# Depthwise convolution: the fourth channel group's 31 taps moved from VectorE to GPSIMD, with a scratch row, a new semaphore and changed waits

A Trainium2 kernel in raw Bass, reviewed for correctness before it was run.

## The reference

~~~python
import jax, jax.numpy as jnp
from jax import lax
import numpy as np
D_MODEL = 1024
BATCH = 1
SEQ = 512
DEPTH = 1
RWKV_WIDTH = 512
HEAD_DIM = 64
N_HEADS = RWKV_WIDTH // HEAD_DIM
CONV_WIDTH = D_MODEL - RWKV_WIDTH
CONV_KERNEL = 31
CONV_PAD = CONV_KERNEL // 2
DECAY_LORA = 64
ICLR_LORA = 64
GATE_LORA = 160
N_DIR = 2
D_FF = 2816
LN_EPS = 1e-5
GN_EPS = 64e-5
NORM_EPS = 1e-12
DEEPNORM_ALPHA = (2.0 * DEPTH) ** 0.25
DEEPNORM_BETA = (8.0 * DEPTH) ** -0.25
SHIFT_COLS = 3 * RWKV_WIDTH + N_DIR * DECAY_LORA + N_DIR * ICLR_LORA + GATE_LORA
IN_COLS = SHIFT_COLS + 2 * CONV_WIDTH
RWKV_SPLITS = (RWKV_WIDTH, 2 * RWKV_WIDTH, 3 * RWKV_WIDTH,
               3 * RWKV_WIDTH + N_DIR * DECAY_LORA,
               3 * RWKV_WIDTH + N_DIR * DECAY_LORA + N_DIR * ICLR_LORA)
kernel_name = "hybrid_rwkv7_conformer_conv_deepnorm_encoder"
def layer_norm(x, g, b, eps=LN_EPS):
    xf = x.astype(jnp.float32)
    mu = jnp.mean(xf, axis=-1, keepdims=True)
    var = jnp.mean(jnp.square(xf - mu), axis=-1, keepdims=True)
    return ((xf - mu) * lax.rsqrt(var + eps) * g + b).astype(x.dtype)
def swiglu_ffn(x, w_in, w_out):
    gate, up = jnp.split(x @ w_in, 2, axis=-1)
    return (jax.nn.silu(gate) * up) @ w_out
def centred_shift(p, mu_prev, mu_next):
    zero = jnp.zeros_like(p[:, :1])
    prev = jnp.concatenate([zero, p[:, :-1]], axis=1)
    nxt = jnp.concatenate([p[:, 1:], zero], axis=1)
    return p + mu_prev * (prev - p) + mu_next * (nxt - p)
def heads(z):
    return z.reshape(*z.shape[:-1], N_HEADS, HEAD_DIM)
def wkv7_bidir_scan(r, w, k, v, kk, a):
    def prep(z):
        z = jnp.stack([z[0], jnp.flip(z[1], axis=1)])
        return jnp.moveaxis(z, 2, 0)
    def both(z):
        return prep(jnp.stack([z, z]))
    xs = (both(r), prep(w), prep(k), both(v), both(kk), prep(a))
    def step(S, inp):
        rt, wt, kt, vt, kkt, at = inp
        sa = jnp.einsum('dbhij,dbhj->dbhi', S, -kkt)
        S = (S * wt[..., None, :] + sa[..., :, None] * (kkt * at)[..., None, :]
             + vt[..., :, None] * kt[..., None, :])
        y = jnp.einsum('dbhij,dbhj->dbhi', S, rt)
        return S, y
    b = r.shape[0]
    s0 = jnp.zeros((N_DIR, b, N_HEADS, HEAD_DIM, HEAD_DIM), jnp.float32)
    _, ys = lax.scan(step, s0, xs)
    y = ys[:, 0] + jnp.flip(ys[:, 1], axis=0)
    return jnp.moveaxis(y, 0, 1)
def rwkv7_mixer(ps, w0, w2, a0, a2, g2, k_k, k_a, r_k, lnx_g, lnx_b):
    ps = ps.astype(jnp.float32)
    bsz, t = ps.shape[0], ps.shape[1]
    r, k, v, wd, ad, gd = jnp.split(ps, RWKV_SPLITS, axis=-1)
    wd = wd.reshape(bsz, t, N_DIR, DECAY_LORA)
    ad = ad.reshape(bsz, t, N_DIR, ICLR_LORA)
    lw = jnp.einsum('btdr,drc->dbtc', jnp.tanh(wd), w2) + w0[:, None, None, :]
    decay = jnp.exp(-jnp.exp(-jax.nn.softplus(-lw) - 0.5))
    a = jax.nn.sigmoid(jnp.einsum('btdr,drc->dbtc', ad, a2) + a0[:, None, None, :])
    g = jax.nn.sigmoid(gd) @ g2
    kk = heads(k * k_k)
    kk = kk / jnp.maximum(jnp.linalg.norm(kk, axis=-1, keepdims=True), NORM_EPS)
    kd = k[None] * (1.0 + (a - 1.0) * k_a)
    rh, vh, kdh = heads(r), heads(v), heads(kd)
    y = wkv7_bidir_scan(rh, heads(decay), kdh, vh, kk, heads(a))
    mu = jnp.mean(y, axis=-1, keepdims=True)
    var = jnp.mean(jnp.square(y - mu), axis=-1, keepdims=True)
    yn = ((y - mu) * lax.rsqrt(var + GN_EPS)).reshape(bsz, t, RWKV_WIDTH) * lnx_g + lnx_b
    bonus = jnp.sum(rh[None] * kdh * r_k, axis=(0, -1))[..., None] * vh
    return (yn + bonus.reshape(bsz, t, RWKV_WIDTH)) * g
def conformer_conv(pc, dw, db, ln_g, ln_b):
    u = pc[..., :CONV_WIDTH] * jax.nn.sigmoid(pc[..., CONV_WIDTH:])
    y = lax.conv_general_dilated(u, dw[:, None, :].astype(u.dtype), window_strides=(1,),
                                 padding=[(CONV_PAD, CONV_PAD)],
                                 dimension_numbers=('NWC', 'WIO', 'NWC'),
                                 feature_group_count=CONV_WIDTH) + db
    return jax.nn.silu(layer_norm(y, ln_g, ln_b))
def setup_inputs(seed: int = 0) -> dict:
    key = jax.random.key(seed)
    ks = jax.random.split(key, 32)
    L, D, C = DEPTH, D_MODEL, RWKV_WIDTH
    f32 = jnp.float32
    def nrm(k, shape, scale):
        return jax.random.normal(k, shape, f32) * scale
    col_scale = jnp.ones((IN_COLS,), f32).at[2 * C:3 * C].set(DEEPNORM_BETA)
    return {
        "x": nrm(ks[0], (BATCH, SEQ, D), 1.0),
        "ffn1_w_in": nrm(ks[1], (L, D, 2 * D_FF), D ** -0.5 * DEEPNORM_BETA),
        "ffn1_w_out": nrm(ks[2], (L, D_FF, D), D_FF ** -0.5 * DEEPNORM_BETA),
        "w_in": nrm(ks[3], (L, D, IN_COLS), D ** -0.5) * col_scale,
        "mu_prev": jax.random.uniform(ks[4], (L, SHIFT_COLS), f32, 0.0, 0.4),
        "mu_next": jax.random.uniform(ks[5], (L, SHIFT_COLS), f32, 0.0, 0.4),
        "w0": jax.random.uniform(ks[6], (L, N_DIR, C), f32, -3.0, 1.0),
        "w2": nrm(ks[7], (L, N_DIR, DECAY_LORA, C), 0.1 * DECAY_LORA ** -0.5),
        "a0": nrm(ks[8], (L, N_DIR, C), 0.1),
        "a2": nrm(ks[9], (L, N_DIR, ICLR_LORA, C), 0.5 * ICLR_LORA ** -0.5),
        "g2": nrm(ks[10], (L, GATE_LORA, C), GATE_LORA ** -0.5),
        "k_k": 0.85 + nrm(ks[11], (L, C), 0.05),
        "k_a": 1.0 + nrm(ks[12], (L, C), 0.05),
        "r_k": nrm(ks[13], (L, N_HEADS, HEAD_DIM), 0.1),
        "lnx_g": 1.0 + nrm(ks[14], (L, C), 0.05),
        "lnx_b": nrm(ks[15], (L, C), 0.02),
        "conv_dw": nrm(ks[16], (L, CONV_KERNEL, CONV_WIDTH), CONV_KERNEL ** -0.5),
        "conv_b": nrm(ks[17], (L, CONV_WIDTH), 0.02),
        "conv_ln_g": 1.0 + nrm(ks[18], (L, CONV_WIDTH), 0.05),
        "conv_ln_b": nrm(ks[19], (L, CONV_WIDTH), 0.02),
        "w_out": nrm(ks[20], (L, D, D), D ** -0.5 * DEEPNORM_BETA),
        "ffn2_w_in": nrm(ks[21], (L, D, 2 * D_FF), D ** -0.5 * DEEPNORM_BETA),
        "ffn2_w_out": nrm(ks[22], (L, D_FF, D), D_FF ** -0.5 * DEEPNORM_BETA),
        "ln1_g": 1.0 + nrm(ks[23], (L, D), 0.05),
        "ln1_b": nrm(ks[24], (L, D), 0.02),
        "ln2_g": 1.0 + nrm(ks[25], (L, D), 0.05),
        "ln2_b": nrm(ks[26], (L, D), 0.02),
        "ln3_g": 1.0 + nrm(ks[27], (L, D), 0.05),
        "ln3_b": nrm(ks[28], (L, D), 0.02),
    }
def reference(x, ffn1_w_in, ffn1_w_out, w_in, mu_prev, mu_next, w0, w2, a0, a2, g2,
              k_k, k_a, r_k, lnx_g, lnx_b, conv_dw, conv_b, conv_ln_g, conv_ln_b, w_out,
              ffn2_w_in, ffn2_w_out, ln1_g, ln1_b, ln2_g, ln2_b, ln3_g, ln3_b):
    for l in range(DEPTH):
        x = layer_norm(DEEPNORM_ALPHA * x + 0.5 * swiglu_ffn(x, ffn1_w_in[l], ffn1_w_out[l]),
                       ln1_g[l], ln1_b[l])
        p = x @ w_in[l]
        ps = centred_shift(p[..., :SHIFT_COLS], mu_prev[l], mu_next[l])
        y_rwkv = rwkv7_mixer(ps, w0[l], w2[l], a0[l], a2[l], g2[l], k_k[l], k_a[l],
                             r_k[l], lnx_g[l], lnx_b[l]).astype(x.dtype)
        y_conv = conformer_conv(p[..., SHIFT_COLS:], conv_dw[l], conv_b[l],
                                conv_ln_g[l], conv_ln_b[l])
        mix = jnp.concatenate([y_rwkv, y_conv], axis=-1) @ w_out[l]
        x = layer_norm(DEEPNORM_ALPHA * x + mix, ln2_g[l], ln2_b[l])
        x = layer_norm(DEEPNORM_ALPHA * x + 0.5 * swiglu_ffn(x, ffn2_w_in[l], ffn2_w_out[l]),
                       ln3_g[l], ln3_b[l])
    return x
_drawn_inputs = setup_inputs
def setup_inputs(seed=0):
    import zlib
    import numpy as np
    out = dict(_drawn_inputs(seed))
    spreads = {}
    factors = {'w2': 8.0,
     'a0': 7.607,
     'k_k': 40.363,
     'k_a': 5.566,
     'lnx_g': 6.515,
     'lnx_b': 31.796,
     'conv_b': 7.473,
     'conv_ln_g': 4.959,
     'conv_ln_b': 23.633,
     'ln2_b': 2.805,
     'ln3_b': 2.741}
    for name, (base, spread) in spreads.items():
        noise = np.random.default_rng([zlib.crc32(name.encode()), seed]).standard_normal(out[name].shape)
        drawn = base * np.exp(spread * noise) if base else spread * noise
        out[name] = __import__('jax').numpy.asarray(drawn.astype(out[name].dtype))
    for name, factor in factors.items():
        out[name] = (out[name] * factor).astype(out[name].dtype)
    return out
~~~

## The kernel before

This version passed the check below.

Parts that the change does not touch are left out, as marked.

~~~python
from contextlib import ExitStack
import math
import concourse.bass as bass
from concourse import mybir
F32 = mybir.dt.float32
F32R = mybir.dt.float32r
F16 = mybir.dt.float16
U8 = mybir.dt.uint8
ALU = mybir.AluOpType
ACT = mybir.ActivationFunctionType
P = 128
SEQ = 512
D_MODEL = 1024
D_FF = 2816
WIDTH = 512
HEAD = 64
TAPS = 31
PAD = TAPS // 2
KT = D_MODEL // P
FT = D_FF // P
JT = WIDTH // P
CHUNK = 128
NC = SEQ // CHUNK
MID = CHUNK // 2 - 1
LEVELS = 7
ALPHA = 2.0 ** 0.25
LN_EPS = 1e-5
GN_EPS = 64e-5
NORM_EPS = 1e-12
KAPPA = math.exp(-0.5)
PROJ = [("wd", 0), ("ad", 0)] + [("k", j) for j in range(JT)] + [("gd", 0), ("gd", 1)]
PROJ += [("r", j) for j in range(JT)] + [("v", j) for j in range(JT)]
PROJ += [(w, j) for j in range(JT) for w in ("conv_gate", "conv_value")]
PROJ_BANKS = 4
FIRST_K = PROJ.index(("k", 0))
RATES_AT = (9,12,15,19)
LAST_PART_AT = (11,14,18,22)
FFN1_IN = 0
FFN1_OUT = FFN1_IN + 2 * FT
PROJ_IN = FFN1_OUT + FT
MIX_OUT = PROJ_IN + len(PROJ)
FFN2_IN = MIX_OUT + KT
FFN2_OUT = FFN2_IN + 2 * FT
N_ITEMS = FFN2_OUT + FT
def param_columns():
    at, col = {}, 0
    for name, n in (("ln1_g", KT), ("ln1_b", KT), ("ln2_g", KT), ("ln2_b", KT), ("ln3_g", KT), ("ln3_b", KT),
# ... lines 48 to 50 left out
        at[name] = col
        col += n
    return at, col
PAR, N_PAR = param_columns()
MU = {("r", j): j for j in range(4)} | {("k", j): 4 + j for j in range(4)} | {("v", j): 8 + j for j in range(4)}
MU |= {("wd", 0): 12, ("ad", 0): 13, ("gd", 0): 14, ("gd", 1): 15}
def encoder_block(nc, x_t, weights, params, lora, gate_tail, ident_c, head_ones_c, tri_c, level_c, out_t):
    spill = nc.dram_tensor("x1_spill", (P, KT * SEQ), F32, kind="Internal").ap()
    with ExitStack() as ctx:
        def sb(name, cols, dt=F32):
            return ctx.enter_context(nc.sbuf_tensor(name, [P, cols], dt))
        def sem(name):
            return ctx.enter_context(nc.semaphore(name))
        par = sb("par", N_PAR)
        own = sb("own", 16 + JT)
        ident = sb("ident", P)
# ... lines 67 to 75 left out
        def at(name, offset, cols, dt=F32):
            return nc.alloc_sbuf_tensor_at(name, [P, cols], dt, offset=base + offset)
        raw = [at(f"w_raw{s}", 4096 * s, 1024) for s in range(2)]
        w_hi = [at(f"w_hi{s}", 8192 + 4096 * s, 1024, F32R) for s in range(2)]
# ... lines 80 to 93 left out
        ULEN = SEQ + 2 * PAD
# ... lines 95 to 100 left out
        v_t = at("v_t", 147456, JT * SEQ)
        u_t = at("u_t", 155648, JT * ULEN)
        wag_t = at("wag_t", 164352, 4 * SEQ)
        lora_s = at("lora_s", 172544, 4 * 512)
        tmp = at("tmp", 180736, 10 * SEQ)
        fac = at("fac", 201216, 2 * JT * (NC - 1))
        tt_i = at("tt_i", 8192, 2 * 4 * P, F16)
        at_r = at("at_r", 10240, 2 * 4 * P, F16)
        x_i = at("x_i", 12288, 2 * 4 * P, F16)
        y_i = at("y_i", 14336, 2 * 4 * P, F16)
        r_i = at("r_i", 16384, 2 * 4 * P, F16)
        x_f = at("x_f", 20480, 2 * 4 * P)
        a_t = at("a_t", 24576, 2 * 2 * 4 * 512)
        inv = at("inv", 57344, 2 * 2 * 4 * P)
        y_t = at("y_t", 65536, JT * SEQ)
        b_tok = at("b_tok", 77824, 4 * P)
        k_tok = at("k_tok", 79872, 4 * P)
        state = at("state", 164352, 8 * P)
        s_new = at("s_new", 172544, 4 * P)
        v_tok = at("v_tok", 180736, NC * WIDTH)
        conv_t = at("conv_t", 188928, JT * SEQ)
        w_c = at("w_c", 197120, 8 * HEAD)
        u_c = at("u_c", 199168, 8 * HEAD)
        cn_std = at("cn_std_t", 131072, 2 * SEQ)
        cn_t = at("cn_t", 135168, JT * SEQ)
        conv_lo = at("conv_lo", 188928, JT * SEQ, F32R)
        gate_t = at("gate_t", 155648, JT * SEQ)
        gn_sq_t = at("gn_sq_t", 81920, JT * SEQ)
        gn_std_t = at("gn_std_t", 98304, JT * SEQ)
        assert base + 201312 <= nc.sbuf_usable_end, (base, nc.sbuf_usable_end)
        ps = [ctx.enter_context(nc.psum_tensor(f"bank{i}", [P, 512], F32)) for i in range(8)]
        def ch(t, j, n=1):
            return t[:, j * SEQ:(j + n) * SEQ]
        def col(name, j=0):
            return par[:, PAR[name] + j:PAR[name] + j + 1]
        consts_loaded = sem("consts_loaded")
        x_loaded = [sem(f"x_loaded{k}") for k in range(KT // 2)]
        lora_loaded = sem("lora_loaded")
# ... lines 139 to 146 left out
        h_ready = sem("h_ready")
        x_high = sem("x_high")
        x_low = sem("x_low")
        ln_in = sem("ln_in")
        ln_sum = sem("ln_sum")
        ln_centered = sem("ln_centered")
        ln_squared = sem("ln_squared")
        ln_var = sem("ln_var")
        ln_std = sem("ln_std")
        ln_rstd = sem("ln_rstd")
        ln_norm = sem("ln_norm")
        ln_out = sem("ln_out")
        ones_set = sem("ones_set")
        eps_set = sem("eps_set")
        own_set = sem("own_set")
        diag_set = sem("diag_set")
        sums_done = sem("sums_done")
        pads_set = sem("pads_set")
        spilled = sem("spilled")
        reloaded = sem("reloaded")
        proj_free = [sem(f"proj_free{b}") for b in range(PROJ_BANKS)]
        proj_part = sem("proj_part")
        vec = sem("vec")
        act_own = sem("act_own")
        tile_done = sem("tile_done")
        conv_done = sem("conv_done")
        cn_sum, cn_cent, cn_sq, cn_var, cn_root, cn_norm, cn_z, cn_sig, conv_out = (
            sem(n) for n in ("cn_sum", "cn_cent", "cn_sq", "cn_var", "cn_root", "cn_norm", "cn_z", "cn_sig", "conv_out"))
        kk_in, kk_sq, kk_ss, kk_norm, kk_ready = (sem(n) for n in ("kk_in", "kk_sq", "kk_ss", "kk_norm", "kk_ready"))
        act_in, lora_mm, lora_act, gate_mm, gate_out = (
            sem(n) for n in ("act_in", "lora_mm", "lora_act", "gate_mm", "gate_out"))
        cum_ready, exp_ready, mult_ready, prep_done, fac_in, fac_ready = (
            sem(n) for n in ("cum_ready", "exp_ready", "mult_ready", "prep_done", "fac_in", "fac_ready"))
        bonus_in, bonus_mm, bonus_out, vtok_mm, vtok_out = (
            sem(n) for n in ("bonus_in", "bonus_mm", "bonus_out", "vtok_mm", "vtok_out"))
        prod_mm, ring_free, prod_out = sem("prod_mm"), [sem("ring_free0"), sem("ring_free1")], sem("prod_out")
        at_ready, xf_ready, nw_mm, r_ready, z_mm, in_mm, inv_ready = (
# ... lines 184 to 196 left out
        for i in range(len(turns) + 1):
            stages = [(what, i, m) for m in range(LEVELS) for what in ("ax", "xy")] + [("residual", i), ("second", i),
                                                                                      ("inverse", i)]
            fill = [("w", i - 1), ("u", i - 1), ("tokens", i - 1)] + [("y", i - 1, p) for p in range(4)] \
                if i else [("values", j) for j in range(JT)] + [("bonus", j) for j in range(JT - 1)]
            ahead = [("product", i + 1, p) for p in range(8)] if i + 1 < len(turns) else [("nothing",)] * 8
            fill += ahead[:2] + [("state", i - 1) if i else ("bonus", JT - 1)] + ahead[2:] + [("nothing",)]
            if i == len(turns) - 1:
                side = [[("conv_sum",)], [], [("conv_var",)], [], [("conv_root", 0), ("conv_root", 1)],
# ... lines 206 to 213 left out
            elif i == len(turns):
# ... lines 215 to 220 left out
                schedule += [("mix_weights", k) for k in range(4, KT + 2)]
            else:
                for before, stage in zip(fill, stages):
                    schedule += [before, stage]
                    if stage == ("ax", i, LEVELS - 1):
                        schedule += [("operand", i + 1, 0)]
                    if stage[0] == "inverse":
                        schedule += [("operand", i + 1, 1)]
        ring_use, uses = {}, 0
        for what, *which in schedule:
            count = {"product": 1, "conv_sum": 1, "conv_var": 1, "gate": 1, "head_sum": 1, "head_var": 1}.get(what, 0)
            if what == "tokens" and turns[which[0]][0] < NC - 1:
                count = 2
            for k in range(count):
                ring_use[(what, *which, k)] = (uses % 2, uses // 2)
                uses += 1
        def power(w):
            return ch(tmp, (3, 0, 4, 8, 9, 5)[w])
        def chunk(n, d):
            return n if d == 0 else NC - 1 - n
        def unit(half, d, u):
            return (half * 2 + d) * 4 + u
        def prod(half, d, u, what):
            c0 = unit(half, d, u) * 512 + {"qb": 0, "rb": 128, "qk": 256, "rk": 384}[what]
            return a_t[:, c0:c0 + 128]
        @block.sync
        def _(sp):
            for s in range(2):
                sp.dma_start(raw[s][:, :], weights[s]).then_inc(raw_landed[s], 16)
            for k in range(0, KT, 2):
                sp.dma_start(ch(x32, k, 2), x_t[:, k * SEQ:(k + 2) * SEQ]).then_inc(x_loaded[k // 2], 16)
            sp.dma_start(par[:, :], params).then_inc(consts_loaded, 16)
            sp.dma_start(ident[:, :], ident_c).then_inc(consts_loaded, 16)
            sp.dma_start(head_ones[:, :], head_ones_c).then_inc(consts_loaded, 16)
            sp.dma_start(tri[:, :], tri_c).then_inc(consts_loaded, 16)
            sp.dma_start(level_f[:, :], level_c).then_inc(consts_loaded, 16)
            with sp.Fori(1, N_ITEMS // 2) as t:
# ... lines 258 to 260 left out
                    sp.wait_ge(lo_ready, g + (s - 1))
                    sp.dma_start(raw[s][:, :], weights[bass.ds(g + s, 1), :, :].rearrange("a p n -> (a p) n"))\
                        .then_inc(raw_landed[s], 16)
            for k in range(KT):
                sp.wait_ge(ln_out, 2 * KT + k + 1)
                sp.dma_start(out_t[:, k * SEQ:(k + 1) * SEQ], ch(x32, k)).then_inc(stored, 16)
            sp.wait_ge(stored, 16 * KT)
        @block.gpsimd
        def _(pool):
            pool.memset(ones[:, :], 1.0).then_inc(ones_set, 1)
            pool.wait_ge(ln_out, KT)
            pool.dma_start(spill, x32[:, :]).then_inc(spilled, 16)
            pool.wait_ge(weights_used, 2 + PROJ_IN)
            for j in range(JT):
                pool.memset(u_t[:, j * ULEN:j * ULEN + PAD], 0.0).then_inc(pads_set, 1)
                pool.memset(u_t[:, (j + 1) * ULEN - PAD:(j + 1) * ULEN], 0.0).then_inc(pads_set, 1)
            pool.dma_start(lora_s[:, 0:1536], lora).then_inc(lora_loaded, 16)
            pool.dma_start(lora_s[0:32, 1536:2048], gate_tail).then_inc(lora_loaded, 16)
            pool.wait_ge(y_mm, len(turns))
            pool.wait_ge(spilled, 16)
            pool.dma_start(x_back[:, :], spill).then_inc(reloaded, 16)
            pool.wait_ge(reloaded, 16)
        @block.tensor
        def _(pe):
            pe.sem_inc(weights_used, 2)
            pe.sem_inc(pairs_free, 2)
            for b in range(PROJ_BANKS):
                pe.sem_inc(proj_free[b], 1)
            def three(bank, s, k, high, low, start, stop):
                wh, wl = w_hi[s][:, k * P:(k + 1) * P], w_lo[s][:, k * P:(k + 1) * P]
                pe.matmul(bank[:, :], wh, high, start=start, stop=False)
                pe.matmul(bank[:, :], wh, low, start=False, stop=False)
                return pe.matmul(bank[:, :], wl, high, start=False, stop=stop)
            def up_pair(g, bank0, bank1, n_x):
                lag = 3
                pe.wait_ge(hi_ready, g + 2)
                pe.wait_ge(lo_ready, g + 2)
# ... lines 298 to 357 left out
            def lora(j):
                if j == 0:
                    pe.wait_ge(lora_loaded, 32)
                    pe.wait_ge(tile_done, 2)
                    pe.wait_ge(act_in, 1)
                    pe.wait_ge(kk_norm, JT)
# ... lines 364 to 386 left out
            def values(j):
                if j == 0:
                    pe.wait_ge(lora_act, 4 * 4)
                    pe.wait_ge(tile_done, 16)
                if j >= 2:
                    pe.wait_ge(vtok_out, j - 1)
# ... lines 393 to 396 left out
            def bonus(j):
                pe.wait_ge(vtok_out, j + 3) if j < 2 else pe.wait_ge(bonus_out, j - 1)
                pe.wait_ge(bonus_in, j + 1)
                pe.matmul(ps[6 + j % 2][:, :], head_ones[:, :], ch(k_t, j), start=True, stop=True)\
# ... lines 401 to 407 left out
            def product(i, p):
                n, half = turns[i]
                if i < 2 and p == 0:
                    pe.wait_ge(prep_done, JT * (i + 1))
                d, u = divmod(p, 4)
                j, rows, c = 2 * half + u // 2, head_rows[u % 2], chunk(n, d)
# ... lines 414 to 506 left out
            def qr_of(i, d, jj, w):
                n, half = turns[i]
                c0 = (((d * JT + 2 * half + jj) * NC + chunk(n, d)) * 2 + w) * CHUNK
                return qr[:, c0:c0 + CHUNK]
            def head_at(d, u):
                return slice((4 * d + u) * HEAD, (4 * d + u + 1) * HEAD)
            def v_of(i, d, u, n_heads=1):
                n, half = turns[i]
                c0 = chunk(n, d) * WIDTH + (4 * half + u) * HEAD
                return v_tok[:, c0:c0 + n_heads * HEAD]
            def run_w(i):
                n, half = turns[i]
                if i:
                    pe.wait_ge(u_out, i)
                else:
                    pe.wait_ge(vtok_out, JT)
                    pe.wait_ge(bonus_out, JT)
# ... lines 524 to 544 left out
            def run_y(i, p):
                n, half = turns[i]
                if p == 0:
                    pe.wait_ge(u_out, i + 1)
                    if i:
                        pe.wait_ge(s_sum, i) if turns[i - 1][0] < NC - 1 else pe.wait_ge(y_out, 2 * i)
                d, jj = pairs[p]
                if n:
# ... lines 553 to 558 left out
                    last = pe.matmul(o, v_of(i, d, u), prod(half, d, u, "rk"), start=False, stop=True,
                                     skip_group_check=True)
                if p == len(pairs) - 1:
                    last.then_inc(y_mm, 1)
            def run_state(i):
                n, half = turns[i]
                if n == NC - 1:
                    return
                pe.wait_ge(tok_out, 2 * (i + 1))
                pe.wait_ge(y_out, 2 * (i + 1))
                for d, jj in pairs:
                    o, t = ps[7][:, pair_at(d, jj)], pair_at(d, jj)
                    pe.matmul(o, b_tok[:, t], u_c[:, t], start=True, stop=False)
                    last = pe.matmul(o, k_tok[:, t], v_of(i, d, 2 * jj, 2), start=False, stop=True)
                last.then_inc(s_mm, 1)
            def conv_sum():
                bank = ring("conv_sum")
                for j in range(JT):
                    pe.wait_ge(conv_done, j + 1)
                    last = pe.matmul(bank[:, :], ones[:, :], ch(conv_t, j), start=j == 0, stop=j == JT - 1)
                last.then_inc(cn_sum, 1)
            def conv_var():
                bank = ring("conv_var")
                for j in range(JT):
                    pe.wait_ge(cn_sq, j + 1)
                    last = pe.matmul(bank[:, :], ones[:, :], ch(cn_t, j), start=j == 0, stop=j == JT - 1)
                last.then_inc(cn_var, 1)
            def gate(j):
                bank = ring("gate", j)
                pe.matmul(bank[:, :], lora_s[:, 1024 + j * P:1024 + (j + 1) * P], ch(wag_t, 2), start=True, stop=False)
                pe.matmul(bank[:, :], lora_s[0:32, 1536 + j * P:1536 + (j + 1) * P], wag_t[0:32, 3 * SEQ:4 * SEQ],
                          start=False, stop=True).then_inc(gate_mm, 1)
            def head_sum(j):
                bank = ring("head_sum", j)
                pe.wait_ge(y_out, 2 * (len(turns) - 1 + j // 2))
                pe.matmul(bank[:, :], head_ones[:, :], ch(y_t, j), start=True, stop=True).then_inc(gn_sum, 1)
            def head_var(j):
# ... lines 596 to 607 left out
            for i in range(KT):
                if i < JT:
                    pe.wait_ge(mix_low, i + 1)
                    down_tile(MIX_OUT + i, i % 2, i, x_hi[:, JT * SEQ:], conv_lo, i == 0, False,
                              order=(2, 3, 4, 5, 6, 7, 0, 1),
                              banks_read={b: (ring_free[b], (uses + 1 - b) // 2) for b in range(2)} if i == 0 else {})
                else:
                    pe.wait_ge(mix_low, i + 1)
                    down_tile(MIX_OUT + i, i % 2, i - JT, x_hi, x_lo, False, i == KT - 1)
# ... lines 617 to 620 left out
        def _(act):
# ... lines 622 to 661 left out
            def decay_tanh():
                act.wait_ge(tile_done, 1)
                act.activation(ch(wag_t, 0), ch(wag_t, 0), ACT.Tanh).then_inc(act_in, 1)
            def kk_square(j):
# ... lines 666 to 670 left out
            def rates(j):
                if j:
                    act.wait_ge(prep_done, 2 * j)
                else:
                    act.wait_ge(kk_ready, JT)
                    act.wait_ge(tile_done, 2 + JT + 2)
                    act.activation(ch(wag_t, 2, 2), ch(wag_t, 2, 2), ACT.Sigmoid).then_inc(act_in, 1)
                for d in range(2):
# ... lines 679 to 724 left out
            def values(j):
                if j == 0:
                    act.wait_ge(prep_done, 2 * JT)
                act.wait_ge(vtok_mm, j + 1)
                act.activation(v_tok[:, :].rearrange("p (c w) -> p c w", c=NC)[:, :, j * P:(j + 1) * P],
                               ps[6 + j % 2][:, :].rearrange("p (c w) -> p c w", c=NC), ACT.Copy).then_inc(vtok_out, 1)
            def xy_stage(i, m):
# ... lines 732 to 737 left out
                if m == LEVELS - 1:
# ... lines 739 to 743 left out
                    for d in range(2):
                        y_part(d)
                else:
                    for d in range(2):
                        if m:
# ... lines 749 to 764 left out
            def tokens(i):
                if turns[i][0] == NC - 1:
                    return
                for t, dst in enumerate((b_tok, k_tok)):
                    act.wait_ge(tok_mm, 2 * i + t + 1)
# ... lines 770 to 781 left out
            def conv_sum():
                for j in range(JT):
                    act.wait_ge(cn_cent, j + 1)
                    act.activation(ch(cn_t, j), ch(conv_t, j), ACT.Square).then_inc(cn_sq, 1)
            def conv_var():
                b = ring_use[("conv_var", 0)][0]
# ... lines 788 to 792 left out
            def conv_norm(j):
                act.wait_ge(cn_norm, j + 1)
                act.activation(ch(conv_t, j), ch(conv_t, j), ACT.Identity, scale=col("conv_ln_g", j),
                               bias=col("conv_ln_b", j)).then_inc(cn_z, 1)
                act.wait_ge(cn_z, j + 1)
                act.activation(ch(cn_t, j), ch(conv_t, j), ACT.Sigmoid).then_inc(cn_sig, 1)
            def conv_high(j):
                act.wait_ge(conv_out, j + 1)
                act.activation(ch(x_hi, JT + j), ch(conv_t, j), ACT.Copy).then_inc(mix_high, 1)
            def mix_weights(k):
                high(MIX_OUT + k, k % 2, (MIX_OUT + k) // 2)
            def head_gate(j):
                act.wait_ge(gn_norm, j + 1)
                act.activation(ch(y_t, j), ch(y_t, j), ACT.Identity, scale=col("lnx_g", j), bias=col("lnx_b", j))\
                    .then_inc(gn_z, 1)
            def head_split(j):
                act.wait_ge(mix_in, j + 1)
                act.activation(ch(x_hi, j), ch(y_t, j), ACT.Copy).then_inc(mix_high, 1)
            def gate(j):
                b = ring_use[("gate", j, 0)][0]
                if j == 0:
                    act.wait_ge(conv_done, JT)
                act.wait_ge(gate_mm, j + 1)
                act.activation(ch(gate_t, j), ps[b][:, :], ACT.Copy).then_inc(gate_out, 1)
                act.wait_ge(gate_out, j + 1)
                act.sem_inc(ring_free[b], 1)
            def head_sum(j):
                act.wait_ge(gn_cent, j + 1)
                act.activation(ch(gn_sq_t, j), ch(y_t, j), ACT.Square).then_inc(gn_sq, 1)
            def head_var(j):
                b = ring_use[("head_var", j, 0)][0]
                act.wait_ge(gn_var, j + 1)
                act.activation(ch(gn_std_t, j), ps[b][:, :], ACT.Sqrt, scale=1.0 / HEAD, bias=eps[3][:, :])\
                    .then_inc(gn_std, 1)
                act.wait_ge(gn_std, j + 1)
                act.sem_inc(ring_free[b], 1)
            steps = {"values": values, "xy": xy_stage, "residual": residual, "second": second, "inverse": inverse,
                     "tokens": tokens, "w": run_w, "u": run_u, "conv_sum": conv_sum, "conv_var": conv_var,
                     "conv_norm": conv_norm, "conv_high": conv_high, "gate": gate, "head_sum": head_sum,
                     "head_var": head_var, "head_gate": head_gate, "head_split": head_split,
# ... lines 833 to 840 left out
        def _(dve):
# ... lines 842 to 874 left out
            def norm(n, items_done, x, residual):
                for k in range(KT):
                    dve.wait_ge(sums_done, (KT - 1) * n + k + 1) if k < KT - 1 else \
                        dve.wait_ge(weights_used, 2 + items_done)
                    dve.scalar_tensor_tensor(ch(y_ln, k), ch(x, k), residual, ps[k][:, :], ALU.mult, ALU.add)\
                        .then_inc(ln_in, 1)
                if n < 2:
                    low(items_done + 1, 1)
                dve.wait_ge(ln_sum, n + 1)
                for k in range(KT):
                    dve.scalar_tensor_tensor(ch(y_ln, k), ps[0][:, :], -1.0 / D_MODEL, ch(y_ln, k), ALU.mult, ALU.add)\
                        .then_inc(ln_centered, 1)
                dve.wait_ge(ln_std, n + 1)
# ... lines 888 to 898 left out
            step(dve.memset(h_reset[:, :], 1.0))
            step(dve.memset(h_reset[:, :].rearrange("p (c t) -> p c t", c=NC)[:, :, 0:1], 0.0))
            low(0, 0)
            low(1, 1)
            for k in range(KT):
                dve.wait_ge(x_high, k + 1)
                dve.tensor_tensor(ch(x_lo, k), ch(x32, k), ch(x_hi, k).bitcast(F32), ALU.subtract).then_inc(x_low, 1)
            dve.wait_ge(consts_loaded, 80)
            step(dve.tensor_copy(level[:, :], level_f[:, :]))
            dve.tensor_copy(ident_h[:, :], ident[:, :]).then_inc(diag_set, 1)
            dve.tensor_scalar(minus_h[:, :], ident[:, :], -1.0, None, ALU.mult).then_inc(diag_set, 1)
            p0, n0 = PAR["mu_prev"], PAR["mu_next"]
            step(dve.tensor_tensor(own[:, 0:16], par[:, p0:p0 + 16], par[:, n0:n0 + 16], ALU.add))
            dve.tensor_scalar(own[:, 0:16], own[:, 0:16], -1.0, 1.0, ALU.mult, ALU.add).then_inc(own_set, 1)
            dve.tensor_scalar(own[:, 16:16 + JT], par[:, PAR["k_a"]:PAR["k_a"] + JT], -1.0, 1.0, ALU.mult, ALU.add)\
                .then_inc(own_set, 1)
            swiglu(FFN1_IN, FFN1_OUT, 0, 0)
            norm(0, PROJ_IN, x32, 2 * ALPHA)
            taps = [(j, k) for j in range(JT) for k in range(TAPS)]
            def tap(j, k):
                window = u_t[:, j * ULEN + k:j * ULEN + k + SEQ]
                weight = par[:, PAR["conv_dw"] + k * JT + j:PAR["conv_dw"] + k * JT + j + 1]
                if k == 0:
                    step(dve.tensor_scalar(ch(conv_t, j), window, weight, col("conv_b", j), ALU.mult, ALU.add))
                elif k < TAPS - 1:
                    step(dve.scalar_tensor_tensor(ch(conv_t, j), window, weight, ch(conv_t, j), ALU.mult, ALU.add))
                else:
                    dve.scalar_tensor_tensor(ch(conv_t, j), window, weight, ch(conv_t, j), ALU.mult, ALU.add)\
                        .then_inc(conv_done, 1)
            def kk_normalized(j):
                dve.wait_ge(kk_norm, j + 1)
                step(dve.tensor_scalar(ch(tmp, j), ch(tmp, j), NORM_EPS, None, ALU.max))
                step(dve.reciprocal(ch(tmp, j), ch(tmp, j)))
                dve.tensor_tensor(ch(kk_t, j), ch(kk_t, j), ch(tmp, j), ALU.mult).then_inc(kk_ready, 1)
            def sums(j, directions):
                for d in directions:
                    if j == 0 and d == 0:
                        dve.wait_ge(kk_ready, JT)
                    rate, a, kd, cum, past = (ch(tmp, 5 * d + i) for i in range(5))
                    c_view = cum.rearrange("p (c t) -> p c t", c=NC)
                    p_view = past.rearrange("p (c t) -> p c t", c=NC)
                    dve.wait_ge(mult_ready, 2 * j + d + 1)
                    step(dve.tensor_tensor_scan(cum, h_reset[:, :], rate, 0.0, ALU.mult, ALU.add))
                    step(dve.tensor_tensor(p_view, c_view, c_view[:, :, MID:MID + 1].to_broadcast([P, NC, CHUNK]),
                                           ALU.subtract))
                    f0 = (d * JT + j) * (NC - 1)
                    dve.tensor_tensor(fac[:, f0:f0 + NC - 1].rearrange("p (c a) -> p c a", a=1),
                                      p_view[:, 0:NC - 1, CHUNK - 1:CHUNK], c_view[:, 1:NC, MID:MID + 1],
                                      ALU.add).then_inc(fac_in, 1)
                    dve.tensor_tensor(rate, past, rate, ALU.subtract).then_inc(cum_ready, 1)
                    step(dve.tensor_tensor(kd, kd, ch(k_t, j), ALU.mult))
                    step(dve.tensor_tensor(a, a, ch(kk_t, j), ALU.mult))
            def operands(j, directions):
                for d in directions:
# ... lines 953 to 965 left out
                    if d:
                        step(dve.tensor_tensor(ch(k_t, j), ch(tmp, 2), kd, ALU.add))
                        dve.scalar_tensor_tensor(ch(k_t, j), ch(k_t, j), col("r_k", j), ch(r_t, j),
                                                 ALU.mult, ALU.mult).then_inc(bonus_in, 1)
                        dve.wait_ge(bonus_in, j + 1)
                    dve.sem_inc(prep_done, 1)
            between = {FIRST_K + 3 + j: [(kk_normalized, j)] for j in range(JT)}
            for j, q in enumerate(RATES_AT):
# ... lines 974 to 978 left out
            for q, (what, j) in enumerate(PROJ):
                g = PROJ_IN + q
                low(g + 2, q % 2) if g + 2 < MIX_OUT else None
                bank, free = ps[q % PROJ_BANKS], proj_free[q % PROJ_BANKS]
                if what == "conv_value":
                    dve.wait_ge(weights_used, g + 3)
                    dve.wait_ge(proj_free[(q - 1) % PROJ_BANKS], 2 + q // PROJ_BANKS)
                    u = u_t[:, j * ULEN + PAD:j * ULEN + PAD + SEQ]
                    step(dve.tensor_tensor(u, bank[:, :], u, ALU.mult))
                    dve.sem_inc(free, 1)
                    dve.sem_inc(tile_done, 1)
                elif what != "conv_gate":
                    parts += 1
# ... lines 992 to 995 left out
                    later, earlier = dst[:, c0 + 1:c0 + SEQ], dst[:, c0:c0 + SEQ - 1]
                    step(dve.scalar_tensor_tensor(later, bank[:, 0:SEQ - 1], col("mu_prev", m), later,
                                                  ALU.mult, ALU.add))
                    step(dve.scalar_tensor_tensor(earlier, bank[:, 1:SEQ], col("mu_next", m), earlier,
                                                  ALU.mult, ALU.add))
                    dve.sem_inc(free, 1)
                    dve.sem_inc(tile_done, 1)
                    if what == "k":
                        dve.tensor_scalar(ch(kk_t, j), ch(k_t, j), col("k_k", j), None, ALU.mult).then_inc(kk_in, 1)
                for part, *which in between.get(q, []):
                    part(*which)
# ... lines 1007 to 1021 left out
            def operand(i, d):
                half = turns[i][1]
                c0 = unit(half, d, 0) * 512
                dve.tensor_tensor(at_r[:, d * 512:(d + 1) * 512].rearrange("p (u s) -> p u s", u=4),
                                  a_t[:, c0:c0 + 4 * 512].rearrange("p (u w) -> p u w", u=4)[:, :, 0:P],
                                  ident[:, :].rearrange("p (a s) -> p a s", a=1).to_broadcast([P, 4, P]),
                                  ALU.add).then_inc(at_ready[d], 1)
            def some_taps(count):
                for _ in range(count):
                    if taps:
                        tap(*taps.pop(0))
            def ax_stage(i, m):
                for d in range(2):
                    dve.wait_ge(lx_mm[d], i * LEVELS + m + 1)
                    l0 = (d * LEVELS + m) * P
                    dve.tensor_tensor(tt_i[:, d * 512:(d + 1) * 512].rearrange("p (u s) -> p u s", u=4),
                                      ps[2 + d][:, :].rearrange("p (u s) -> p u s", u=4),
                                      level[:, l0:l0 + P].rearrange("p (a s) -> p a s", a=1).to_broadcast([P, 4, P]),
                                      ALU.mult).then_inc(t_ready[d], 1)
            def xy_stage(i, m):
                some_taps((3, 3, 3, 2, 0, 0, 1)[m])
            def residual(i):
                some_taps(2)
            def second(i):
                some_taps(2)
            def inverse(i):
                some_taps(2)
            def run_y(i, p):
                n, half = turns[i]
                if p < 3:
                    return
                dve.wait_ge(y_mm, i + 1)
                for d in range(2):
                    dst = y_t[:, 2 * half * SEQ:(2 * half + 2) * SEQ].rearrange("p (j c t) -> p j c t", j=2, c=NC)[
                        :, :, chunk(n, d), :]
                    src = ps[7][:, 2 * d * CHUNK:(2 * d + 2) * CHUNK].rearrange("p (j t) -> p j t", j=2)
                    if n < NC // 2:
                        dve.tensor_copy(dst, src).then_inc(y_out, 1)
                    else:
                        dve.tensor_tensor(dst, src, dst, ALU.add).then_inc(y_out, 1)
            def run_state(i):
                n, half = turns[i]
                if n == NC - 1:
                    return
                dve.wait_ge(s_mm, i + 1)
                now = state[:, half * 4 * P:(half + 1) * 4 * P]
                if n:
                    dve.tensor_tensor(s_new[:, :], ps[7][:, :], now, ALU.add).then_inc(s_sum, 1)
                else:
                    dve.tensor_copy(s_new[:, :], ps[7][:, :]).then_inc(s_sum, 1)
                dve.wait_ge(s_sum, i + 1)
                for d in range(2):
                    for jj in range(2):
                        f = (d * JT + 2 * half + jj) * (NC - 1) + (n if d == 0 else NC - 2 - n)
                        c0 = (2 * d + jj) * P
                        dve.scalar_tensor_tensor(now[:, c0:c0 + P], s_new[:, c0:c0 + P], fac[:, f:f + 1],
                                                 head_ones[:, :], ALU.mult, ALU.mult).then_inc(s_out, 1)
            def conv_sum():
                b = ring_use[("conv_sum", 0)][0]
                dve.wait_ge(cn_sum, 1)
                for j in range(JT):
                    dve.scalar_tensor_tensor(ch(conv_t, j), ps[b][:, :], -1.0 / WIDTH, ch(conv_t, j),
                                             ALU.mult, ALU.add).then_inc(cn_cent, 1)
                dve.wait_ge(cn_cent, JT)
                dve.sem_inc(ring_free[b], 1)
# ... lines 1087 to 1091 left out
            def conv_norm(j):
                dve.tensor_tensor(ch(conv_t, j), ch(conv_t, j), ch(cn_std, 1), ALU.mult).then_inc(cn_norm, 1)
            def conv_swish():
                for j in range(JT):
                    dve.wait_ge(cn_sig, j + 1)
                    dve.tensor_tensor(ch(conv_t, j), ch(conv_t, j), ch(cn_t, j), ALU.mult).then_inc(conv_out, 1)
            def conv_low():
                for j in range(JT):
                    dve.wait_ge(mix_high, j + 1)
                    dve.tensor_tensor(ch(conv_lo, j), ch(conv_t, j), ch(x_hi, JT + j).bitcast(F32), ALU.subtract)\
                        .then_inc(mix_low, 1)
            def mix_weights(k):
                if k <= KT:
                    low(MIX_OUT + k, k % 2)
            def head_sum(j):
                b = ring_use[("head_sum", j, 0)][0]
                dve.wait_ge(gn_sum, j + 1)
                dve.scalar_tensor_tensor(ch(y_t, j), ps[b][:, :], -1.0 / HEAD, ch(y_t, j), ALU.mult, ALU.add)\
                    .then_inc(gn_cent, 1)
                dve.wait_ge(gn_cent, j + 1)
# ... lines 1112 to 1136 left out
def kernel(**inputs):
# ... lines 1138 to 1196 left out
    aps = {n: nc.dram_tensor(n + "_in", v.shape, mybir.dt.from_np(v.dtype), kind="ExternalInput").ap()
           for n, v in arrays.items()}
    out_t = nc.dram_tensor("out_t", (P, KT * SEQ), F32, kind="ExternalOutput").ap()
# ... lines 1200 to 1204 left out
~~~

## The change

The 31-tap depthwise convolution ran wholly on VectorE, in the gaps of the chunked WKV turns. This version gives channel group `j = JT - 1` to the otherwise idle GPSIMD engine. Each tap after tap 0 becomes a `tensor_scalar` into the scratch row `tapped`, followed by a `tensor_tensor` add into `conv_t`. VectorE keeps three groups and spreads fewer taps over each turn. TensorE's convolution sum waits on `pool_taps` for the last group, and ScalarE's gate waits on `cn_sum` before reusing the bytes of `u_t`.

~~~diff
--- before.py
+++ after.py
@@ -116,8 +116,9 @@
         b_tok = at("b_tok", 77824, 4 * P)
         k_tok = at("k_tok", 79872, 4 * P)
         state = at("state", 164352, 8 * P)
         s_new = at("s_new", 172544, 4 * P)
+        tapped = at("tapped", 174592, SEQ)
         v_tok = at("v_tok", 180736, NC * WIDTH)
         conv_t = at("conv_t", 188928, JT * SEQ)
         w_c = at("w_c", 197120, 8 * HEAD)
         u_c = at("u_c", 199168, 8 * HEAD)
@@ -161,8 +162,9 @@
         own_set = sem("own_set")
         diag_set = sem("diag_set")
         sums_done = sem("sums_done")
         pads_set = sem("pads_set")
+        pool_taps = sem("pool_taps")
         spilled = sem("spilled")
         reloaded = sem("reloaded")
         proj_free = [sem(f"proj_free{b}") for b in range(PROJ_BANKS)]
         proj_part = sem("proj_part")
@@ -235,8 +237,10 @@
                 ring_use[(what, *which, k)] = (uses % 2, uses // 2)
                 uses += 1
         def power(w):
             return ch(tmp, (3, 0, 4, 8, 9, 5)[w])
+        def tap_weight(j, k):
+            return par[:, PAR["conv_dw"] + k * JT + j:PAR["conv_dw"] + k * JT + j + 1]
         def chunk(n, d):
             return n if d == 0 else NC - 1 - n
         def unit(half, d, u):
             return (half * 2 + d) * 4 + u
@@ -275,8 +279,19 @@
                 pool.memset(u_t[:, j * ULEN:j * ULEN + PAD], 0.0).then_inc(pads_set, 1)
                 pool.memset(u_t[:, (j + 1) * ULEN - PAD:(j + 1) * ULEN], 0.0).then_inc(pads_set, 1)
             pool.dma_start(lora_s[:, 0:1536], lora).then_inc(lora_loaded, 16)
             pool.dma_start(lora_s[0:32, 1536:2048], gate_tail).then_inc(lora_loaded, 16)
+            pool.wait_ge(prep_done, 2 * JT)
+            pool.wait_ge(tile_done, 16 + JT)
+            j = JT - 1
+            for k in range(TAPS):
+                window, weight = u_t[:, j * ULEN + k:j * ULEN + k + SEQ], tap_weight(j, k)
+                out = ch(conv_t, j) if k == 0 else tapped[:, :]
+                pool.tensor_scalar(out, window, weight, col("conv_b", j) if k == 0 else 0.0, ALU.mult, ALU.add)\
+                    .then_inc(pool_taps, 1)
+                if k:
+                    pool.wait_ge(pool_taps, 2 * k)
+                    pool.tensor_tensor(ch(conv_t, j), ch(conv_t, j), tapped[:, :], ALU.add).then_inc(pool_taps, 1)
             pool.wait_ge(y_mm, len(turns))
             pool.wait_ge(spilled, 16)
             pool.dma_start(x_back[:, :], spill).then_inc(reloaded, 16)
             pool.wait_ge(reloaded, 16)
@@ -573,9 +588,9 @@
                 last.then_inc(s_mm, 1)
             def conv_sum():
                 bank = ring("conv_sum")
                 for j in range(JT):
-                    pe.wait_ge(conv_done, j + 1)
+                    pe.wait_ge(conv_done, j + 1) if j < JT - 1 else pe.wait_ge(pool_taps, 2 * TAPS - 1)
                     last = pe.matmul(bank[:, :], ones[:, :], ch(conv_t, j), start=j == 0, stop=j == JT - 1)
                 last.then_inc(cn_sum, 1)
             def conv_var():
                 bank = ring("conv_var")
@@ -810,9 +825,9 @@
                 act.activation(ch(x_hi, j), ch(y_t, j), ACT.Copy).then_inc(mix_high, 1)
             def gate(j):
                 b = ring_use[("gate", j, 0)][0]
                 if j == 0:
-                    act.wait_ge(conv_done, JT)
+                    act.wait_ge(cn_sum, 1)
                 act.wait_ge(gate_mm, j + 1)
                 act.activation(ch(gate_t, j), ps[b][:, :], ACT.Copy).then_inc(gate_out, 1)
                 act.wait_ge(gate_out, j + 1)
                 act.sem_inc(ring_free[b], 1)
@@ -913,12 +928,12 @@
             dve.tensor_scalar(own[:, 16:16 + JT], par[:, PAR["k_a"]:PAR["k_a"] + JT], -1.0, 1.0, ALU.mult, ALU.add)\
                 .then_inc(own_set, 1)
             swiglu(FFN1_IN, FFN1_OUT, 0, 0)
             norm(0, PROJ_IN, x32, 2 * ALPHA)
-            taps = [(j, k) for j in range(JT) for k in range(TAPS)]
+            taps = [(j, k) for j in range(JT - 1) for k in range(TAPS)]
             def tap(j, k):
                 window = u_t[:, j * ULEN + k:j * ULEN + k + SEQ]
-                weight = par[:, PAR["conv_dw"] + k * JT + j:PAR["conv_dw"] + k * JT + j + 1]
+                weight = tap_weight(j, k)
                 if k == 0:
                     step(dve.tensor_scalar(ch(conv_t, j), window, weight, col("conv_b", j), ALU.mult, ALU.add))
                 elif k < TAPS - 1:
                     step(dve.scalar_tensor_tensor(ch(conv_t, j), window, weight, ch(conv_t, j), ALU.mult, ALU.add))
@@ -1038,9 +1053,9 @@
                                       ps[2 + d][:, :].rearrange("p (u s) -> p u s", u=4),
                                       level[:, l0:l0 + P].rearrange("p (a s) -> p a s", a=1).to_broadcast([P, 4, P]),
                                       ALU.mult).then_inc(t_ready[d], 1)
             def xy_stage(i, m):
-                some_taps((3, 3, 3, 2, 0, 0, 1)[m])
+                some_taps((2, 2, 2, 1, 0, 0, 1)[m])
             def residual(i):
                 some_taps(2)
             def second(i):
                 some_taps(2)
~~~

## The check

The check is the build for the chip, then a run in the instruction-level simulator with its race detector on. The run must end, and the outputs must be finite and agree with the reference within bounds. The ways it can end:

A. it passes
B. a data race: two accesses to the same memory (SBUF, PSUM or DRAM) that nothing orders, a PSUM bank conflict among them
C. a semaphore race: a wait that different increments can meet, or an increment or clear that is not ordered with a wait and can change what the wait sees
D. deadlock or hang: instructions wait on each other for ever, whether the build finds the cycle, the simulator stops, or the run times out
E. NaN or inf turns up in an output or on the way
F. wrong values: finite, but they differ from the reference by more than the check allows
G. a read of memory that was never written or still holds another tile's data, or an access out of bounds
H. the build refuses the kernel: no space, an operand or instruction that the hardware rules do not allow, or a check of the builder such as low-precision accumulation
I. the chip stops the program with an error

## The review, before the run

**Space for `tapped`.** It covers 174592..176640. `s_new` ends at 172544+2048=174592. The gate weights `lora_s[:, 1024:]` start at 172544+4096=176640. The row therefore reuses `lora_s` columns 512..1023, the second LoRA matrix. Its last TensorE read precedes ScalarE's rates, then VectorE's operands, then `prep_done`. `pool.wait_ge(prep_done, 2 * JT)` closes this.

**`conv_t` group 3.** It occupies 195072..197120, which is `tmp` row 7, direction 1's `kd`. Its last visible use is the stepped `dve.tensor_tensor(ch(k_t, j), ch(tmp, 2), kd, ALU.add)`, before the eighth `prep_done`. `power` uses rows 3, 0, 4, 8, 9 and 5, never 7. Safe.

**Inputs.**
- `tile_done` counts 16 shifted projections plus 4 `conv_value` tiles, so `16 + JT` is the full 20. The last one follows a stepped write of group 3's interior of `u_t`.
- `par` is ordered through VectorE's earlier `consts_loaded` wait.

**Counts.**
- `pool_taps` gets 31+30=61 increments, and TensorE waits for `2 * TAPS - 1` = 61.
- Inside the loop, after tap k's product the total is 2k, so `wait_ge(pool_taps, 2 * k)` covers both that product and the previous add.
- VectorE now has 93 taps. Each turn offers 8 in `xy_stage` plus 6, so 14, and seven turns give 98. All are issued before the last turn's `conv_sum`.
- `conv_done` now ends at 3, and both visible waits on it were adapted.

**Reuse of `u_t`.** `gate_t` overlays it. `act.wait_ge(cn_sum, 1)` follows TensorE's waits on three `conv_done` and 61 `pool_taps`, so every window read is complete. The visible side list starts with `conv_sum`, and no cycle is seen.

**`x_back`.** Its DMA waits for the final `y_mm`. The final turn's output follows `conv_sum` on TensorE, so the GPSIMD work has finished.

**Scratch reuse.** Product k+1 overwrites `tapped` with no wait after add k, which reads it. This is a write after a read on one engine and on the same partitions. The Trainium skill's GPSIMD page says each core serves its own 16 partitions and finishes its share of one instruction before starting the next. This is probably accepted, though no semaphore states it.

**Pads: the least trusted place.** Tap 0 reads `u_t[:, 3*ULEN : 3*ULEN+512]`. Its first 15 columns are the left pad, and later windows reach the right pad. GPSIMD wrote these with `pool.memset(...).then_inc(pads_set, 1)`. The new code waits for `prep_done` and `tile_done` but never for `pads_set`.

Issue order on one engine does not prove that a write has completed. This kernel treats it that way itself: VectorE steps its `h_reset` memsets and its `level` copy long before it reads them, and the new loop waits on its own `pool_taps`.

The pads would be covered if VectorE waits for `pads_set` before its twentieth `tile_done`. The visible `conv_value` branch waits explicitly on `weights_used` and `proj_free`, not on `pads_set`. The natural place for the old wait is after the projection loop, before VectorE's first tap, which is too late to travel through either semaphore. In that case the memset and the tap 0 read have no ordering path. The values would still be right in simulation, so the race detector would be what stops the run. A `pool.wait_ge(pads_set, 2 * JT)` would close it.

**Operands and numerics.** All operands are fp32 in SBUF starting at partition 0. GPSIMD touches no PSUM. One pointer scalar with an immediate 0.0 should be legal. A separate rounding of each product is harmless.

Chances: A 0.38, B 0.50, C 0.02, D 0.03, E 0.01, F 0.01, G 0.01, H 0.03, I 0.01.

Forecast: B.

## The result

The version failed with a data race.

~~~text
RaceCondition: Single-core race (core 0)
WRITE(tapped_93) without proper synchronization with prior op READ(tapped_93) which is Pool instruction #20, but this WRITE is only synchronized with Pool instructions through #19.
Prior Instruction I-183 :  PL TensorTensor wait:S[pool_taps]>=2 out=[dt.float32@conv_t_95_set+1536:[[2048, 128], [1, 512]]] in=[dt.float32@conv_t_95_set+1536:[[2048, 128], [1, 512]], dt.float32@tapped_93_set:[[512, 128], [1, 512]]] op=AluOpType.add  update:S[pool_taps]++1
Current Instruction I-184 :  PL TensorScalarPtr out=[dt.float32@tapped_93_set:[[512, 128], [1, 512]]] in=[dt.float32@u_t_75_set+1628:[[2168, 128], [1, 512]], dt.float32@par_set+127:[[252, 128], [1, 1]], 0] op0=AluOpType.mult reverse0=False op1=AluOpType.add reverse1=False apply_transpose=False is_tensor_scalar_addr=False is_scalar_tensor_tensor=False is_tensor_tensor_scan=False negate_second_output=False  update:S[pool_taps]++1
~~~

## The repair

A later version passed the same check. Against the failing version:

~~~diff
--- before.py
+++ after.py
@@ -279,18 +279,20 @@
                 pool.memset(u_t[:, j * ULEN:j * ULEN + PAD], 0.0).then_inc(pads_set, 1)
                 pool.memset(u_t[:, (j + 1) * ULEN - PAD:(j + 1) * ULEN], 0.0).then_inc(pads_set, 1)
             pool.dma_start(lora_s[:, 0:1536], lora).then_inc(lora_loaded, 16)
             pool.dma_start(lora_s[0:32, 1536:2048], gate_tail).then_inc(lora_loaded, 16)
             pool.wait_ge(prep_done, 2 * JT)
             pool.wait_ge(tile_done, 16 + JT)
             j = JT - 1
             for k in range(TAPS):
                 window, weight = u_t[:, j * ULEN + k:j * ULEN + k + SEQ], tap_weight(j, k)
+                if k:
+                    pool.wait_ge(pool_taps, 2 * k - 1)
                 out = ch(conv_t, j) if k == 0 else tapped[:, :]
                 pool.tensor_scalar(out, window, weight, col("conv_b", j) if k == 0 else 0.0, ALU.mult, ALU.add)\
                     .then_inc(pool_taps, 1)
                 if k:
                     pool.wait_ge(pool_taps, 2 * k)
                     pool.tensor_tensor(ch(conv_t, j), ch(conv_t, j), tapped[:, :], ALU.add).then_inc(pool_taps, 1)
             pool.wait_ge(y_mm, len(turns))
             pool.wait_ge(spilled, 16)
             pool.dma_start(x_back[:, :], spill).then_inc(reloaded, 16)
~~~

## Why

The fault is a write-after-read pair on the scratch row `tapped`, inside the new GPSIMD loop. For every `k` after 0 the loop first issues the product, `pool.tensor_scalar(out, window, weight, ...)` with `out = tapped[:, :]`. Only then does it reach `pool.wait_ge(pool_taps, 2 * k)` and the add that reads `tapped`. Nothing between add `k - 1` and product `k` waits for add `k - 1`.

The message can be placed by counting. `ULEN` is 512 + 2·15 = 542, so group 3 starts at 1626. The current instruction reads `u_t_75_set+1628`, which makes it the product of tap 2. The prior instruction carries `wait:S[pool_taps]>=2`, so it is the add of tap 1.

The order is as follows:

1. Product 0 writes `conv_t` and raises `pool_taps` to 1.
2. Product 1 writes `tapped` and raises it to 2.
3. Add 1 waits for 2, reads `tapped` and will raise the count to 3.
4. Product 2 writes `tapped` with no wait of its own. The latest wait passed is the one for 2, which covers product 1 but not add 1.

That agrees with the report: the write "is only synchronized with Pool instructions through #19", while the read is #20. The next wait, for 4, would cover add 1, but it stands behind product 2. Tap 1 cannot show the fault, because product 1 is the first write of `tapped` in this loop. Taps 2 to 30 all have the same gap. The run stopped at the first.

The repair adds `pool.wait_ge(pool_taps, 2 * k - 1)` before each product with `k` above 0. By then one product 0 and `k - 1` pairs have been issued, so 1 + 2(k − 1) = 2k − 1 increments exist. From `k = 2` on, waiting for all of them requires add `k - 1` to have completed, and so to have finished reading `tapped`. At `k = 2` the wait is for 3, exactly the missing increment. At `k = 1` it waits only for product 0 and protects nothing in `tapped`. The order it creates is a real completion order on the semaphore, so it removes the unordered pair and does not hide it.

The rest of the change has nothing to do with the fault. The repaired version keeps `pool.wait_ge(pool_taps, 2 * TAPS - 1)` on TensorE, the gate's `act.wait_ge(cn_sum, 1)`, the 93 VectorE taps, the `some_taps` counts and the address of `tapped`, and it passed.

The pads are the other candidate. Tap 0 reads columns that GPSIMD's own memsets wrote, and the loop has no `pads_set` wait. The repair adds none, and that version passed the same check, so the check has no objection there. Whether an order reaches the loop through lines left out, or the detector accepts the pair for another reason, is not settled by what is printed. The failing run stopped at its first report, so it alone says nothing of later instructions. The passing run does.

## On a chip

Probably only the checker objects. The Trainium skill's GPSIMD page says that each core serves the same 16 partitions of every instruction and starts the next one when it has finished its share of the last, so a core would finish reading its part of `tapped` before overwriting it. That is an inference from the page; nothing was run on a chip.

## The review in hindsight

The letter was right, but the place named was not. The review saw the failing pair and let it go: "This is probably accepted, though no semaphore states it." It took a statement about how the cores run as reason to expect that the race detector would be content, and the detector rejected this pair for want of synchronization.

Its next section, on the pads, held the opposite standard: "Issue order on one engine does not prove that a write has completed." Applied to the reads of `tapped` as well, that standard finds the fault. Writing the waits against the trips would also have shown it. Before product 2 the last wait passed is for 2, while add 1 supplies increment 3. The loop already waited on its own semaphore for the product-to-add direction, and the return direction had no counterpart.

The 0.50 on B rested mainly on the pads instead. The suggested `pool.wait_ge(pads_set, 2 * JT)` would not have removed the reported race, and the passing version has no such wait in the loop. The review did limit the pads claim to the case that the left-out lines carry no earlier wait.

## What to carry to other kernels

When a loop of compute instructions on one engine other than TensorE reuses a single scratch buffer, check both directions: the reader needs a wait or an explicit drain after the writer, and the next trip's writer needs one after the previous reader. For each write, count the increments that the last wait passed really covers, because a wait placed after the write comes one instruction too late. Do not let an argument about in-order execution on one engine other than TensorE stand in for a wait or an explicit drain: the run above rejected such a pair on GPSIMD.
